# A change to a kernel

A Trainium2 kernel in Tile for eight cores. Each change is traced through the code before it is run; then its result is given, and at the end why.

## The inputs

From the reference program:

~~~python
D_MODEL = 1024
BATCH = 1
SEQ = 1024
DEPTH = 1
CHUNK = 64
N_MIXERS = 2
D_FF = 2816
N_Q_HEADS = 16
N_KV_HEADS = 4
HEAD_DIM = 64
GQA_GROUP = N_Q_HEADS // N_KV_HEADS
Q_DIM = N_Q_HEADS * HEAD_DIM
KV_DIM = N_KV_HEADS * HEAD_DIM
QKV_DIM = Q_DIM + 2 * KV_DIM
WINDOW = 128
WINDOW_CHUNKS = WINDOW // CHUNK
N_PREV_CHUNKS = WINDOW_CHUNKS - 1
KEY_SPAN = WINDOW_CHUNKS * CHUNK
EXPAND = 2
D_INNER = EXPAND * D_MODEL
SSM_HEAD_DIM = 64
SSM_HEADS = D_INNER // SSM_HEAD_DIM
SSM_GROUPS = 8
HEADS_PER_GROUP = SSM_HEADS // SSM_GROUPS
D_STATE = 128
CONV_WIDTH = 4
CONV_DIM = D_INNER + 2 * SSM_GROUPS * D_STATE
IN_PROJ_DIM = D_INNER + CONV_DIM + SSM_HEADS
DT_MIN = 0.001
DT_MAX = 0.1
NORM_EPS = 1e-6
kernel_name = "hybrid_swa_sink_mamba2_macaron"
~~~

The reference program's inputs, by name, type and shape, before any split over the cores:

~~~text
x: bfloat16 [1, 1024, 1024]
ffn1_norm: bfloat16 [1, 1024]
ffn1_w_gate: bfloat16 [1, 1024, 2816]
ffn1_w_up: bfloat16 [1, 1024, 2816]
ffn1_w_down: bfloat16 [1, 2816, 1024]
mix_norm: bfloat16 [1, 1024]
ffn2_norm: bfloat16 [1, 1024]
ffn2_w_gate: bfloat16 [1, 1024, 2816]
ffn2_w_up: bfloat16 [1, 1024, 2816]
ffn2_w_down: bfloat16 [1, 2816, 1024]
attn_w_qkv: bfloat16 [1, 1024, 1536]
attn_b_qkv: bfloat16 [1, 1536]
attn_sinks: bfloat16 [1, 16]
attn_w_o: bfloat16 [1, 1024, 1024]
attn_b_o: bfloat16 [1, 1024]
ssm_w_in: bfloat16 [0, 1024, 6176]
ssm_conv_w: bfloat16 [0, 4, 4096]
ssm_conv_b: bfloat16 [0, 4096]
ssm_dt_bias: bfloat16 [0, 32]
ssm_a_log: bfloat16 [0, 32]
ssm_d: bfloat16 [0, 32]
ssm_norm: bfloat16 [0, 2048]
ssm_w_out: bfloat16 [0, 2048, 1024]
final_norm: bfloat16 [1024]
~~~

## The kernel

This version passes the check below.

~~~python
import numpy as np
import concourse.bass as bass
from concourse import mybir
from concourse.libnrt import (
    PhysicalAddress,
    get_dma_mask_from_physical,
    logical_to_physical_core_id,
)
F32 = mybir.dt.float32
F16 = mybir.dt.float16
BF16 = mybir.dt.bfloat16
ALU = mybir.AluOpType
ACTF = mybir.ActivationFunctionType
AX = mybir.AxisListType
POOL = mybir.EngineType.Pool
ORDERED = {POOL, mybir.EngineType.SP, mybir.EngineType.PE, mybir.EngineType.DVE, mybir.EngineType.Activation}
P = 128
D = 1024
KT = 8
FS = 1408
CH = [256, 384, 384, 384]
CH0 = [0, 256, 640, 1024]
ASCALE = 1.0 / 16.0
def input_shard_spec():
    return {
        "ffn1_w_gate": (None, None, "hbm"),
        "ffn1_w_up": (None, None, "hbm"),
        "ffn1_w_down": (None, "hbm", None),
        "ffn2_w_gate": (None, None, "hbm"),
        "ffn2_w_up": (None, None, "hbm"),
        "ffn2_w_down": (None, "hbm", None),
        "attn_w_o": (None, "hbm", None),
        "attn_sinks": (None, "hbm"),
    }
def kernel(tc, ins, outs):
    nc = tc.nc
    out = outs[0]
    first_np = np.ones((8, P, 3), np.float32)
    first_np[:, :, 1] = 0.0
    first_np[0:2, :, 0] = 0.0
    first_np[0:2, :, 1] = 1.0
    first_np[0:2, 0:64, 2] = 0.5
    first_dram = nc.inline_tensor(first_np, name="first_chunk")
    ident_dram = nc.inline_tensor(np.eye(P, dtype=np.float16), name="ident16")
    from contextlib import ExitStack
    with ExitStack() as es:
        cst = es.enter_context(tc.sbuf_pool(name="cst", bufs=1))
        wp = es.enter_context(tc.sbuf_pool(name="wp", bufs=1))
        ap = es.enter_context(tc.sbuf_pool(name="ap", bufs=1))
        sp = es.enter_context(tc.sbuf_pool(name="sp", bufs=2))
        sgp = es.enter_context(tc.sbuf_pool(name="sgp", bufs=4))
        acc = es.enter_context(tc.psum_pool(name="acc", bufs=6))
        yps = es.enter_context(tc.psum_pool(name="yps", bufs=1))
        es.enter_context(tc.manual_schedule(engines=ORDERED))
        ident = cst.tile([P, P], F16, name="ident")
        rows1 = cst.tile([8, P], BF16, name="rows1")
        stream = []
        def after(d, other, reason):
            tc.add_manual_dep(
                d.ins, other.ins.name, mybir.DependencyInfo(mybir.DependencyClass.Sync, mybir.DependencyReason.DATA), reason=reason
            )
        held = []
        def release(n, gate=None):
            for i in range(min(n, len(held))):
                wload(*held.pop(0), gate=gate if i == 0 else None)
        def hold(dst, src, depth=3):
            held.append((dst, src, depth))
        def wload(dst, src, depth=3, gate=None):
            d = nc.sync.dma_start(out=dst, in_=src)
            if len(stream) >= depth:
                after(d, stream[-depth], "short weight queue")
            if gate is not None:
                after(d, gate, "the exchange goes first")
            stream.append(d)
        direct = wload
        pids = [nc.scalar.partition_id()]
        x_sb = [ap.tile([P, D], BF16, name=f"x{b}") for b in range(2)]
        def load_x(b, sl):
            q, pid = (nc.scalar, nc.sync)[b], pids[b]
            q.dma_start(out=x_sb[b][:, sl], in_=ins["x"][0][bass.ds((pid // 2) * P + b * 512, P), sl])
        H = [slice(0, 512), slice(512, 1024)]
        PIECES = [slice(0, 384), slice(384, 768), slice(768, 1024)]
        for sl in H:
            load_x(0, sl)
        nc.scalar.preload_act_table(ACTF.Exp)
        def load_gu(n, c, depth=3):
            wload = direct if n == 1 else hold
            wg = wp.tile([P, KT, CH[c]], BF16, name=f"wg_{n}_{c}", tag=f"wg{c}")
            wu = wp.tile([P, KT, CH[c]], BF16, name=f"wu_{n}_{c}", tag=f"wu{c}")
            ks = 4 if c == 0 else 2
            for k in range(0, KT, ks):
                for t, s in ((wg, "gate"), (wu, "up")):
                    src = ins[f"ffn{n}_w_{s}"][0].rearrange("(k p) f -> p k f", p=P)
                    wload(t[:, k : k + ks, :], src[:, k : k + ks, CH0[c] : CH0[c] + CH[c]], depth)
                    if n == 1 and c == 0 and k == 0 and s == "gate":
                        nc.sync.dma_start(out=ident[:], in_=ident_dram[:])
                        nc.sync.dma_start(out=rows1[:], in_=ins["ffn1_norm"][0].rearrange("(k p) -> k p", p=P))
                        pids.append(nc.sync.partition_id())
                if n == 1 and c == 0 and k == 0:
                    load_x(1, slice(0, 1024))
            return wg, wu
        def load_wd(n, depth=3):
            wload = direct if n == 1 else hold
            tiles = [wp.tile([P, 2 if f < 10 else 1, D], BF16, name=f"wd_{n}_{f}", tag=f"wd{f}") for f in range(0, 11, 2)]
            src = ins[f"ffn{n}_w_down"][0].rearrange("(k p) d -> p k d", p=P)
            for p, sl in enumerate(PIECES):
                for i, t in enumerate(tiles):
                    wload(t[:, :, sl], src[:, 2 * i : min(2 * i + 2, 11), sl], depth + (0, 0, 2)[p])
            return [tiles[f // 2][:, f % 2, :] for f in range(11)]
        gu1 = [load_gu(1, c, 5) for c in range(4)]
        wd1 = load_wd(1, 5)
        hb_s = pids[1] % 2
        wqkv = ins["attn_w_qkv"][0].rearrange("(k p) f -> p k f", p=P)
        wk = wp.tile([P, KT, P], BF16, name="wk")
        wv = wp.tile([P, KT, P], BF16, name="wv")
        wq = wp.tile([P, KT, 512], BF16, name="wq")
        wo = wp.tile([P, 4, D], BF16, name="wo")
        boB = cst.tile([P, D], BF16, name="boB")
        fnB = cst.tile([P, D], BF16, name="fnB")
        def load_k(k, gate=None):
            wload(wk[:, k : k + 4, :], wqkv[:, k : k + 4, bass.ds(hb_s * 128 + 1024, 128)], 7, gate)
        load_k(0)
        wosrc = ins["attn_w_o"][0].rearrange("(k p) d -> p k d", p=P)
        def load_attn(gate):
            for k in (0, 4):
                wload(wv[:, k : k + 4, :], wqkv[:, k : k + 4, bass.ds(hb_s * 128 + 1280, 128)], 4, gate=None if k else gate)
            for j in (0, 256):
                for k in (0, 4):
                    wload(wq[:, k : k + 4, j : j + 256], wqkv[:, k : k + 4, bass.ds(hb_s * 512 + j, 256)], 4)
            wload(boB[:], ins["attn_b_o"][:, :].to_broadcast([P, D]), 4)
            wload(wo[:, 0, :], wosrc[:, 0, :], 4)
        def load_wo(gate):
            for k in range(1, 4):
                wload(wo[:, k, :], wosrc[:, k, :], 4, gate=gate if k == 1 else None)
        def load_ffn2():
            gu = [load_gu(2, c) for c in range(4)]
            wd = load_wd(2)
            hold(fnB[:], ins["final_norm"][None, :].to_broadcast([P, D]))
            return gu, wd
        warm_w = cst.tile([P, 512], BF16, name="warm_w")
        nc.vector.memset(warm_w[:], 0.0)
        def keep_warm(n):
            wps = acc.tile([P, 512], F32, name="wps", tag="acc")
            for i in range(n):
                nc.tensor.matmul(wps[:], warm_w[:, 0:P], warm_w[:], start=True, stop=True)
        keep_warm(5)
        ident_b = cst.tile([P, P], BF16, name="ident_b")
        nc.vector.tensor_copy(ident_b[:], ident[:])
        mhalf = cst.tile([P, 1], F32, name="mhalf")
        nc.vector.memset(mhalf[:], -0.5)
        cols = cst.tile([P, 32], F32, name="cols")
        cols1 = cst.tile([P, 8], F32, name="cols1")
        cols_ps = acc.tile([P, 32], BF16, name="cols_ps", tag="acc")
        nc.tensor.transpose(cols_ps[:, 0:8], rows1[:], ident_b[0:8, 0:8])
        nc.vector.tensor_copy(cols1[:], cols_ps[:, 0:8])
        keep_warm(8)
        rows = cst.tile([32, P], BF16, name="rows")
        bvB = cst.tile([P, P], BF16, name="bvB")
        sinkB = cst.tile([P, 8], BF16, name="sinkB")
        first = cst.tile([P, 3], F32, name="first")
        k_own = cst.tile([P, 2, 64], F16, name="k_own")
        nsink = cst.tile([P, 2, 2, 2], F32, name="nsink")
        sinkf = cst.tile([P, 2, 2, 2], F32, name="sinkf")
        def load_consts():
            pid_g = nc.gpsimd.partition_id()
            hb_g = pid_g % 2
            bq = ins["attn_b_qkv"]
            nc.gpsimd.memset(rows[:], 0.0)
            nc.gpsimd.dma_start(out=rows[8:16, :], in_=ins["mix_norm"][0].rearrange("(k p) -> k p", p=P))
            nc.gpsimd.dma_start(out=rows[16:24, :], in_=ins["ffn2_norm"][0].rearrange("(k p) -> k p", p=P))
            nc.gpsimd.dma_start(out=rows[0:4, :], in_=bq[0][bass.ds(hb_g * 512, 512)].rearrange("(k p) -> k p", p=P))
            nc.gpsimd.dma_start(out=rows[4:5, :], in_=bq[:, bass.ds(hb_g * 128 + 1024, 128)])
            nc.gpsimd.dma_start(out=bvB[:], in_=bq[:, bass.ds(hb_g * 128 + 1280, 128)].to_broadcast([P, P]))
            nc.gpsimd.dma_start(out=sinkB[:], in_=ins["attn_sinks"][:, :].to_broadcast([P, 8]))
            nc.gpsimd.dma_start(out=first[:], in_=first_dram[bass.ds(pid_g, 1), :, :].rearrange("o p c -> (o p) c"))
        def prep_consts():
            cps = acc.tile([P, 32], BF16, name="cps", tag="acc")
            nc.tensor.transpose(cps[:, 0:24], rows[0:24, :], ident_b[0:24, 0:24])
            nc.vector.tensor_copy(cols[:, 0:24], cps[:, 0:24])
            for h in range(2):
                src = sinkB[:, 4 * h : 4 * h + 4].rearrange("p (j e) -> p e j", e=2)
                nc.vector.tensor_scalar(nsink[:, h], src, -1.0, None, op0=ALU.mult)
                nc.vector.tensor_copy(sinkf[:, h], src)
        def square_act(x, ss, add):
            junk = sp.tile([P, 512], F16, name="junk", tag="junk")
            nc.scalar.activation(junk[:, 0 : x.shape[-1]], x, ACTF.Square, scale=1.0 / 32.0, accum_out=ss)
            if add:
                nc.gpsimd.tensor_scalar(ss, ss, add, None, op0=ALU.add)
        def square_dve(x, ss, init):
            junk = sp.tile([P, 512], F16, name="junkv", tag="junkv")
            nc.vector.tensor_tensor_reduce(junk[:, 0 : x.shape[-1]], x, x, 1.0 / 1024.0, init, ALU.mult, ALU.add, ss)
        def rstd_of(ss):
            r = sp.tile([P, 1], F32, name="rstd", tag="rstd")
            nc.gpsimd.tensor_tensor(r[:], ss, mhalf[:], op=ALU.pow)
            return r
        KORD = [0, 1, 5, 2, 3, 4, 6, 7]
        def normalize(x_t, r):
            hn = sp.tile([P, D], F16, name="hn", tag="hn")
            nc.vector.tensor_scalar(hn[:, 0:256], x_t[:, 0:256], r[:], None, op0=ALU.mult)
            nc.vector.tensor_scalar(hn[:, 256:640], x_t[:, 256:640], r[:], None, op0=ALU.mult)
            nc.scalar.activation(hn[:, 640:1024], x_t[:, 640:1024], ACTF.Copy, scale=r[:])
            return hn
        def to_T(hn, wc, widx, dst, order=((0, 2), (5, 3), (2, 3))):
            for a, n in order:
                tp = acc.tile([P, n, P], F16, name="tp", tag="acc")
                for k in range(n):
                    nc.tensor.transpose(tp[:, k, :], hn[:, (a + k) * P : (a + k + 1) * P], ident[:])
                if a < 5:
                    nc.vector.tensor_tensor(
                        dst[:, a : a + n, :], tp[:], wc[:, widx + a : widx + a + n].unsqueeze(2).to_broadcast([P, n, P]), op=ALU.mult
                    )
                else:
                    for k in range(n):
                        nc.scalar.activation(dst[:, a + k, :], tp[:, k, :], ACTF.Copy, scale=wc[:, widx + a + k : widx + a + k + 1])
        CI = [(c, fi) for c in range(4) for fi in range(CH[c] // P)]
        def gate_up_mm(wgu, fs, hT, units=None, gu=None):
            n = len(fs)
            if gu is None:
                gu = acc.tile([P, 2, n, P], F32, name="gu", tag="acc")
            for j, i in units or [(j, i) for i in range(n) for j in range(2)]:
                c, fi = CI[fs[i]]
                for k in KORD:
                    nc.tensor.matmul(
                        gu[:, j, i, :], wgu[c][j][:, k, fi * P : (fi + 1) * P], hT[:, k, :], start=(k == KORD[0]), stop=(k == KORD[-1])
                    )
            return gu
        def silu(gu, n):
            th = sgp.tile([P, 2, P], F32, name="th", tag="th")
            nc.scalar.activation(th[:, 0:n], gu[:, 0], ACTF.Tanh, scale=0.5)
            vv = sgp.tile([P, 2, P], F32, name="vv", tag="vv")
            nc.vector.scalar_tensor_tensor(vv[:, 0:n], th[:, 0:n], 1.0, gu[:, 0], op0=ALU.add, op1=ALU.mult)
            return vv
        def times_up(gu, vv, fs, act):
            n = len(fs)
            nc.vector.scalar_tensor_tensor(act[:, fs[0] : fs[0] + n, :], gu[:, 1], 0.5 * ASCALE, vv[:, 0:n], op0=ALU.mult, op1=ALU.mult)
        def gate_up_act(gu, fs, act):
            times_up(gu, silu(gu, len(fs)), fs, act)
        def gate_up(wgu, fs, hT, act):
            gate_up_act(gate_up_mm(wgu, fs, hT), fs, act)
        def new_y(own_banks=True):
            if own_banks:
                return [yps.tile([P, 384], F32, name="y0", tag="y0"), yps.tile([P, 384], F32, name="y1", tag="y1"), None]
            return [None, None, None]
        def y_tile(y, i):
            if y[i] is None:
                y[i] = acc.tile([P, PIECES[i].stop - PIECES[i].start], F32, name=f"y{i}", tag="acc")
            return y[i]
        def down(y, i, act, wd, fs=range(11)):
            y_tile(y, i)
            for f in fs:
                nc.tensor.matmul(y[i][:], act[:, f, :], wd[f][:, PIECES[i]], start=(f == 0), stop=(f == 10))
        class Exchange:
            def __init__(self, key, y, base, mul):
                self.key, self.y, self.base, self.mul = key, y, base, mul
                self.ys = sp.tile([P, D], F16, name="ys", tag="ys")
                self.xr = sp.tile([P, D], F32, name="xr", tag="xr")
                self.xn = ap.tile([P, D], F32, name="xn%d%d" % key, tag="x%d%d" % (key[0] % 2, key[1]))
                self.ss = sp.tile([P, 3], F32, name="ss", tag="ss3")
            def evict(self, i, eng):
                sl = PIECES[i]
                if eng is nc.scalar:
                    return nc.scalar.activation(self.ys[:, sl], self.y[i][:], ACTF.Copy, scale=self.mul)
                return nc.vector.tensor_scalar(self.ys[:, sl], self.y[i][:], self.mul, None, op0=ALU.mult)
            def send(self, pieces=range(3)):
                dst = yrecv[self.key]
                for arm in arms():
                    pa = phys(arm, (arm.logical % 8) ^ 1)
                    for i in pieces:
                        sl = PIECES[i]
                        cc.remote_dma(
                            dst[:, sl],
                            self.ys[:, sl],
                            remote_sem=sem_y[self.key][i],
                            pid=pa.pnc,
                            routing_id=pa.rid,
                            dma_engine_mask=mask_of(arm, pa),
                        )
            def base_add(self, i):
                sl = PIECES[i]
                nc.vector.scalar_tensor_tensor(self.xr[:, sl], self.y[i][:], self.mul, self.base[:, sl], op0=ALU.mult, op1=ALU.add)
            def base_add_pool(self, i):
                sl = PIECES[i]
                nc.gpsimd.tensor_tensor(self.xr[:, sl], self.ys[:, sl], self.base[:, sl], op=ALU.add)
            def merge(self, i):
                sl = PIECES[i]
                dst = yrecv[self.key]
                cc.wait_inc(sem_y[self.key][i], 16, acquire=[dst[:, sl]])
                nc.vector.tensor_tensor(self.xn[:, sl], dst[:, sl], self.xr[:, sl], op=ALU.add)
            def square(self, i):
                sl, ss = PIECES[i], self.ss
                if i < 2:
                    square_act(self.xn[:, sl], ss[:, i : i + 1], (1e-6, None)[i])
                else:
                    square_dve(self.xn[:, sl], ss[:, 2:3], ss[:, 0:1])
            def first(self):
                self.evict(0, nc.scalar)
                self.base_add(0)
            def second(self, merge0=True):
                last = self.evict(1, nc.scalar)
                if merge0:
                    self.merge(0)
                self.base_add(1)
                return last
            def third(self):
                self.evict(2, nc.scalar)
                self.send()
                self.base_add(2)
            def rest(self, merge0=False):
                if merge0:
                    self.merge(0)
                self.square(0)
                for i in (1, 2):
                    self.merge(i)
                    self.square(i)
            def rstd(self):
                ss = self.ss
                nc.gpsimd.tensor_tensor(ss[:, 2:3], ss[:, 2:3], ss[:, 1:2], op=ALU.add)
                return rstd_of(ss[:, 2:3])
        MF = 0.5 / ASCALE
        hT1 = [ap.tile([P, KT, P], F16, name=f"hT1_{b}") for b in range(2)]
        act1 = [ap.tile([P, 11, P], F16, name=f"act1_{b}", tag=f"act{b}") for b in range(2)]
        ss = [sp.tile([P, 2], F32, name="ss", tag="ss") for b in range(2)]
        square_act(x_sb[0][:, 0:512], ss[0][:, 0:1], 1e-6)
        square_dve(x_sb[0][:, 512:1024], ss[0][:, 1:2], ss[0][:, 0:1])
        r0 = rstd_of(ss[0][:, 1:2])
        hn0 = normalize(x_sb[0], r0)
        square_act(x_sb[1][:, 0:512], ss[1][:, 0:1], 1e-6)
        to_T(hn0, cols1, 0, hT1[0], ((0, 2), (2, 3), (5, 3)))
        square_dve(x_sb[1][:, 512:1024], ss[1][:, 1:2], ss[1][:, 0:1])
        r1 = rstd_of(ss[1][:, 1:2])
        gus = [gate_up_mm(gu1, (0,), hT1[0])]
        hn1 = normalize(x_sb[1], r1)
        gus.append(gate_up_mm(gu1, (1,), hT1[0]))
        to_T(hn1, cols1, 0, hT1[1], ((0, 2), (2, 3), (5, 3)))
        for f in range(2):
            gate_up_act(gus[f], (f,), act1[0])
        load_consts()
        yrecv = {(s, b): ap.tile([P, D], F16, name=f"yr_{s}_{b}") for s in (1, 2, 3) for b in range(2)}
        hx_recv = [ap.tile([P, 2, P], F16, name=f"hx_recv{b}") for b in range(2)]
        hx_send = [ap.tile([P, 2, P], F16, name=f"hx_send{b}") for b in range(2)]
        gath = [ap.tile([P, 3, D], (BF16, F16)[b], name=f"gath{b}") for b in range(2)]
        gath_r = ap.tile([P, 3], F32, name="gath_r")
        for b in range(2):
            nc.gpsimd.memset(hx_send[b][0:64, 1, :], 0.0)
            nc.gpsimd.memset(gath[b][:], 0.0)
        nc.gpsimd.memset(gath_r[:], 0.0)
        cc = es.enter_context(
            tc.collective(
                replica_groups=[list(range(8))],
                shared_outs=[t[:] for t in yrecv.values()] + [h[:] for h in hx_recv] + [g[:] for g in gath] + [gath_r[:]],
                sems=24,
            )
        )
        sem_y = {k: cc.sems[3 * i : 3 * i + 3] for i, k in enumerate(yrecv)}
        sem_h = cc.sems[18:20]
        sem_g = [[cc.sems[20]] * 3, cc.sems[21:24]]
        def phys(arm, r):
            base = arm.logical - arm.logical % 8
            return PhysicalAddress.from_phys(logical_to_physical_core_id(base + r, arm.node_id_4, trn_type="TRN2"))
        def mask_of(arm, pa):
            return get_dma_mask_from_physical(arm.pa.phys, pa.phys)
        def mask8(arm, pa):
            m = mask_of(arm, pa)
            return sum(1 << i for i in [i for i in range(16) if m >> i & 1][:8])
        def arms():
            return tc.SwitchCoreId([POOL], n=512)
        def halo_send(b):
            for arm in arms():
                rk = arm.logical % 8
                pa = phys(arm, (rk + 2) % 8)
                m = mask8(arm, pa)
                if rk < 6:
                    cc.remote_dma(hx_recv[b][:], hx_send[b][:], remote_sem=sem_h[b], pid=pa.pnc, routing_id=pa.rid, dma_engine_mask=m)
                elif b == 0:
                    for o in range(2):
                        cc.remote_dma(hx_recv[o][:], hx_send[0][:], remote_sem=sem_h[o], pid=pa.pnc, routing_id=pa.rid, dma_engine_mask=m)
        qT = [ap.tile([P, 4, P], F16, name=f"qT{b}") for b in range(2)]
        kT = [ap.tile([P, 2, 192], F16, name=f"kT{b}") for b in range(2)]
        vP = [[ap.tile([P, P], F16, name=f"vP{b}{i}") for i in range(2)] for b in range(2)]
        hT2 = [ap.tile([P, KT, P], F16, name=f"hT2_{b}") for b in range(2)]
        def kv(b):
            h = hT2[b]
            kp = acc.tile([P, P], F32, name="kp", tag="acc")
            vp = acc.tile([P, P], F32, name="vp", tag="acc")
            for k in KORD:
                nc.tensor.matmul(kp[:], wk[:, k, :], h[:, k, :], start=(k == KORD[0]), stop=(k == KORD[-1]))
            for k in KORD:
                nc.tensor.matmul(vp[:], h[:, k, :], wv[:, k, :], start=(k == KORD[0]), stop=(k == KORD[-1]))
            lo, hi = slice(0, 64), slice(64, 128)
            nc.vector.tensor_scalar(kT[b][lo, 0, 64:192], kp[lo, :], cols[lo, 4:5], None, op0=ALU.add)
            nc.vector.tensor_scalar(kT[b][hi, 1, 64:192], kp[hi, :], cols[hi, 4:5], None, op0=ALU.add)
            nc.vector.tensor_copy(kT[b][hi, 0, 64:192], kT[b][lo, 0, 64:192])
            nc.vector.tensor_copy(kT[b][lo, 1, 64:192], kT[b][hi, 1, 64:192])
            nc.vector.tensor_tensor(hx_send[b][64:128, 1, :], vp[64:128, :], bvB[64:128, :], op=ALU.add)
            last = nc.vector.tensor_copy(hx_send[b][:, 0, :].rearrange("p (v t) -> p v t", v=2), kT[b][:, :, 128:192])
            halo_send(b)
            return vp, last
        def keep_own(b):
            if b == 0:
                nc.vector.tensor_scalar(k_own[:], kT[b][:, :, 64:128], first[:, 1:2], None, op0=ALU.mult)
        def v_pairs(b, vp):
            nc.vector.tensor_tensor(vP[b][1][:], vp[:], bvB[:], op=ALU.add)
            nc.vector.tensor_tensor(vP[b][0][64:128, :], vp[0:64, :], bvB[0:64, :], op=ALU.add)
        def q_proj(b, split=True, before_last=None):
            h = hT2[b]
            for jp in range(2):
                qp = acc.tile([P, 2, P], F32, name="qp", tag="acc")
                for j in range(2):
                    if jp + j == 2 and before_last is not None:
                        before_last()
                    for k in KORD:
                        nc.tensor.matmul(
                            qp[:, j, :], wq[:, k, (2 * jp + j) * P : (2 * jp + j + 1) * P], h[:, k, :], start=(k == KORD[0]), stop=(k == KORD[-1])
                        )
                for j in (2 * jp, 2 * jp + 1):
                    if jp == 0 or not split:
                        nc.scalar.activation(qT[b][:, j, :], qp[:, j - 2 * jp, :], ACTF.Identity, bias=cols[:, j : j + 1])
                    else:
                        nc.vector.tensor_scalar(qT[b][:, j, :], qp[:, j - 2, :], cols[:, j : j + 1], None, op0=ALU.add)
        def halo_k(b):
            cc.wait_inc(sem_h[b], 8, acquire=[hx_recv[b][:]])
            hk = hx_recv[b][:, 0, :].rearrange("p (v t) -> p v t", v=2)
            if b == 0:
                nc.vector.scalar_tensor_tensor(kT[b][:, :, 0:64], hk, first[:, 0:1], k_own[:], op0=ALU.mult, op1=ALU.add)
            else:
                nc.vector.tensor_copy(kT[b][:, :, 0:64], hk)
        def halo_v(b):
            if b == 0:
                nc.vector.tensor_scalar(vP[b][0][0:64, :], hx_recv[b][64:128, 1, :], first[64:128, 0:1], None, op0=ALU.mult)
            else:
                nc.vector.tensor_copy(vP[b][0][0:64, :], hx_recv[b][64:128, 1, :])
        def scores(b, h):
            sc = [acc.tile([P, 2, P], F32, name=f"sc{h}0", tag="acc"), yps.tile([P, 2, P], F32, name=f"sc{h}1", tag=f"y{h}")]
            for i in (1, 0):
                for e in range(2):
                    rs = slice(e * 64, e * 64 + 64)
                    for j in range(2):
                        nc.tensor.matmul(
                            sc[e][i * 64 : i * 64 + 64, j, :],
                            qT[b][rs, 2 * h + j, i * 64 : i * 64 + 64],
                            kT[b][rs, h, i * 64 : i * 64 + P],
                            start=True,
                            stop=True,
                        )
            return sc
        def softmax_tiles():
            pr = sp.tile([P, 2, 4, P], F16, name="pr", tag="pr")
            return [pr] + [sp.tile([P, 2, 4], F32, name=n, tag=n) for n in ("mx", "nm", "sm", "st", "ri")]
        def row_max(sc, sfx, h):
            pr, mx, nm, sm, st, ri = sfx
            sk = [t[:, h].rearrange("p e j -> p (e j)") for t in (nsink, sinkf)]
            for e in range(2):
                t = slice(2 * e, 2 * e + 2)
                nc.vector.tensor_reduce(mx[:, h, t], sc[e][:], axis=AX.X, op=ALU.max)
                nc.vector.scalar_tensor_tensor(nm[:, h, t], mx[:, h, t], -0.125, sk[0][:, t], op0=ALU.mult, op1=ALU.min)
            nc.vector.tensor_tensor(st[:, h], nm[:, h], sk[1], op=ALU.add)
        def exps(sc, sfx, h, ns=range(4)):
            pr, mx, nm, sm, st, ri = sfx
            for n in ns:
                nc.scalar.activation(
                    pr[:, h, n, :], sc[n // 2][:, n % 2, :], ACTF.Exp, bias=nm[:, h, n : n + 1], scale=0.125, accum_out=sm[:, h, n : n + 1]
                )
                if n == 1:
                    nc.scalar.activation(st[:, h], st[:, h], ACTF.Exp)
        def softmax_scale(sfx, h, b):
            pr, mx, nm, sm, st, ri = sfx
            if b == 0:
                nc.vector.scalar_tensor_tensor(ri[:, h], sm[:, h], first[:, 2:3], st[:, h], op0=ALU.mult, op1=ALU.add)
            else:
                nc.vector.tensor_tensor(ri[:, h], sm[:, h], st[:, h], op=ALU.add)
            nc.vector.reciprocal(ri[:, h], ri[:, h])
            for n in range(4):
                nc.vector.tensor_scalar(pr[:, h, n, :], pr[:, h, n, :], ri[:, h, n : n + 1], None, op0=ALU.mult)
        def p_transpose(pr, pt, h):
            for lo in (0, 2):
                pt_ps = acc.tile([P, 2, P], F16, name="pt_ps", tag="acc")
                for k in range(2):
                    nc.tensor.transpose(pt_ps[:, k, :], pr[:, h, lo + k, :], ident[:])
                if lo == 0 or h == 0:
                    nc.scalar.activation(pt[:, h, lo : lo + 2], pt_ps[:], ACTF.Copy)
                else:
                    nc.vector.tensor_copy(pt[:, h, 2:4], pt_ps[:])
        def pv(b, pt, h, oT):
            op = acc.tile([P, 2, P], F32, name="op", tag="acc")
            for e in range(2):
                for j in range(2):
                    for i in range(2):
                        nc.tensor.matmul(
                            op[e * 64 : e * 64 + 64, j, i * 64 : i * 64 + 64],
                            vP[b][i][:, h * 64 : h * 64 + 64],
                            pt[:, h, 2 * e + j, i * 64 : i * 64 + 64],
                            start=True,
                            stop=True,
                        )
            nc.scalar.activation(oT[:, 2 * h : 2 * h + 2], op[:], ACTF.Copy)
        def w_o(y, i, oT, h):
            y_tile(y, i)
            for j in (2 * h, 2 * h + 1):
                nc.tensor.matmul(y[i][:], oT[:, j, :], wo[:, j, PIECES[i]], start=(j == 0), stop=(j == 3))
        def add_bo(x):
            nc.gpsimd.tensor_tensor(x[:], x[:], boB[:], op=ALU.add)
        out_v = out[0].rearrange("(b g p) d -> b p g d", b=2, p=P)
        def final0(ex):
            xf = sp.tile([P, D], F32, name="xf", tag="xr")
            fo = ap.tile([P, D], BF16, name="fo0")
            for sl in PIECES:
                nc.vector.tensor_tensor(xf[:, sl], ex.xn[:, sl], fnB[:, sl], op=ALU.mult)
            r = ex.rstd()
            nc.vector.tensor_scalar(fo[:, 0:640], xf[:, 0:640], r[:], None, op0=ALU.mult)
            nc.scalar.activation(fo[:, 640:1024], xf[:, 640:1024], ACTF.Copy, scale=r[:])
            for arm in arms():
                rk = arm.logical % 8
                pa = phys(arm, 0)
                sl = H[rk % 2]
                if rk // 2 > 0:
                    cc.remote_dma(
                        gath[0][:, rk // 2 - 1, sl],
                        fo[:, sl],
                        remote_sem=sem_g[0][0],
                        pid=pa.pnc,
                        routing_id=pa.rid,
                        dma_engine_mask=mask8(arm, pa),
                    )
                if rk == 0:
                    cc.wait_inc(sem_g[0][0], 48, acquire=[gath[0][:]])
            nc.sync.dma_start(out=out_v[0][:, 0, :], in_=fo[:])
            nc.sync.dma_start(out=out_v[0][:, 1:4, :], in_=gath[0][:])
        xf1 = sp.tile([P, D], F16, name="xf1", tag="ys")
        def to_rank0(arm, dst, src):
            pa = phys(arm, 0)
            cc.remote_dma(
                dst,
                src,
                remote_sem=sem_g[1][arm.logical % 8 // 2 - 1],
                pid=pa.pnc,
                routing_id=pa.rid,
                dma_engine_mask=mask8(arm, pa),
            )
        def gain1(ex, i):
            sl = PIECES[i]
            nc.vector.tensor_tensor(xf1[:, sl], ex.xn[:, sl], fnB[:, sl], op=ALU.mult)
        def send_rows(half, pieces):
            for arm in arms():
                g = arm.logical % 8 // 2
                if g > 0 and arm.logical % 2 == half:
                    for i in pieces:
                        to_rank0(arm, gath[1][:, g - 1, PIECES[i]], xf1[:, PIECES[i]])
        def final1(r):
            fo = ap.tile([P, 4, D], BF16, name="fo1")
            for arm in arms():
                g = arm.logical % 8 // 2
                if g > 0 and arm.logical % 2 == 0:
                    to_rank0(arm, gath_r[:, g - 1 : g], r[:])
                if arm.logical % 8 == 0:
                    for i in range(3):
                        cc.wait_inc(sem_g[1][i], 32, acquire=[gath[1][:, i, :], gath_r[:, i : i + 1]])
            nc.vector.tensor_scalar(fo[:, 0, 0:640], xf1[:, 0:640], r[:], None, op0=ALU.mult)
            nc.scalar.activation(fo[:, 0, 640:1024], xf1[:, 640:1024], ACTF.Copy, scale=r[:])
            nc.sync.dma_start(out=out_v[1][:, 0, :], in_=fo[:, 0, :])
            for g in range(1, 4):
                nc.vector.tensor_scalar(fo[:, g, 0:800], gath[1][:, g - 1, 0:800], gath_r[:, g - 1 : g], None, op0=ALU.mult)
                nc.scalar.activation(fo[:, g, 800:1024], gath[1][:, g - 1, 800:1024], ACTF.Copy, scale=gath_r[:, g - 1 : g])
                nc.sync.dma_start(out=out_v[1][:, g, :], in_=fo[:, g, :])
        def g1(b, *fs):
            gate_up(gu1, fs, hT1[b], act1[b])
        g1(1, 0, 1)
        g1(0, 2, 3)
        g1(0, 4)
        g1(1, 2)
        g1(0, 5, 6)
        prep_consts()
        g1(1, 3)
        g1(0, 7, 8)
        g1(0, 9)
        g1(0, 10)
        y = new_y()
        ex = Exchange((1, 0), y, x_sb[0], MF)
        down(y, 0, act1[0], wd1)
        ex.first()
        ex.send((0,))
        gu4 = gate_up_mm(gu1, (4,), hT1[1], [(0, 0)])
        down(y, 1, act1[0], wd1)
        load_k(4, ex.evict(1, nc.scalar))
        ex.send((1,))
        ex.base_add(1)
        ex.merge(0)
        down(y, 2, act1[0], wd1)
        last = ex.evict(2, nc.scalar)
        ex.send((2,))
        load_attn(last)
        ex.square(0)
        ex.base_add(2)
        ex.merge(1)
        ex.square(1)
        ex.merge(2)
        ex.square(2)
        gate_up_mm(gu1, (4,), hT1[1], [(1, 0)], gu4)
        gu56 = gate_up_mm(gu1, (5, 6), hT1[1])
        r = ex.rstd()
        vv56 = silu(gu56, 2)
        hn = normalize(ex.xn, r)
        gu78 = gate_up_mm(gu1, (7, 8), hT1[1], [(0, 0), (1, 0)])
        to_T(hn, cols, 8, hT2[0])
        gate_up_act(gu4, (4,), act1[1])
        times_up(gu56, vv56, (5, 6), act1[1])
        gate_up_mm(gu1, (7, 8), hT1[1], [(0, 1)], gu78)
        x1 = [ex.xn, None]
        vp, last = kv(0)
        load_wo(last)
        gu2, wd2 = load_ffn2()
        release(8)
        keep_own(0)
        q_proj(0, False)
        gate_up_mm(gu1, (7, 8), hT1[1], [(1, 1)], gu78)
        v_pairs(0, vp)
        halo_k(0)
        halo_v(0)
        add_bo(x1[0])
        sfx = softmax_tiles()
        sc0 = scores(0, 0)
        row_max(sc0, sfx, 0)
        sc1 = scores(0, 1)
        row_max(sc1, sfx, 1)
        exps(sc0, sfx, 0)
        gu9x = gate_up_mm(gu1, (9, 10), hT1[1], [(0, 0), (1, 0), (0, 1)])
        softmax_scale(sfx, 0, 0)
        exps(sc1, sfx, 1)
        softmax_scale(sfx, 1, 0)
        vv78 = silu(gu78, 2)
        y = new_y()
        ex11 = Exchange((1, 1), y, x_sb[1], MF)
        down(y, 0, act1[1], wd1, range(0, 7))
        pt = sp.tile([P, 2, 4, P], F16, name="pt", tag="pt")
        oT = sp.tile([P, 4, P], F16, name="oT", tag="oT")
        p_transpose(sfx[0], pt, 0)
        gate_up_mm(gu1, (9, 10), hT1[1], [(1, 1)], gu9x)
        pv(0, pt, 0, oT)
        p_transpose(sfx[0], pt, 1)
        y2 = new_y(False)
        ex20 = Exchange((2, 0), y2, x1[0], 1.0)
        times_up(gu78, vv78, (7, 8), act1[1])
        gate_up_act(gu9x, (9, 10), act1[1])
        w_o(y2, 0, oT, 0)
        pv(0, pt, 1, oT)
        w_o(y2, 1, oT, 0)
        w_o(y2, 2, oT, 0)
        w_o(y2, 0, oT, 1)
        release(99, ex20.evict(0, nc.scalar))
        w_o(y2, 1, oT, 1)
        ex20.evict(1, nc.scalar)
        w_o(y2, 2, oT, 1)
        ex20.evict(2, nc.scalar)
        ex20.send()
        ex20.base_add_pool(2)
        ex20.base_add(0)
        ex20.base_add(1)
        down(y, 0, act1[1], wd1, range(7, 11))
        ex11.evict(0, nc.scalar)
        ex11.send((0,))
        down(y, 1, act1[1], wd1)
        for i in range(3):
            ex20.merge(i)
            ex20.square(i)
        r = ex20.rstd()
        ex11.evict(1, nc.scalar)
        ex11.send((1,))
        hn = normalize(ex20.xn, r)
        ex11.base_add_pool(0)
        ex11.base_add_pool(1)
        down(y, 2, act1[1], wd1)
        ex11.evict(2, nc.scalar)
        ex11.send((2,))
        hT3 = [ap.tile([P, KT, P], F16, name=f"hT3_{b}", tag=f"hT2_{b}") for b in range(2)]
        act2 = [ap.tile([P, 11, P], F16, name=f"act2_{b}", tag=f"act{b}") for b in range(2)]
        to_T(hn, cols, 16, hT3[0])
        ex11.base_add(2)
        def g2(b, *fs):
            gate_up(gu2, fs, hT3[b], act2[b])
        for i in range(3):
            ex11.merge(i)
            ex11.square(i)
        gu01 = gate_up_mm(gu2, (0, 1), hT3[0])
        r = ex11.rstd()
        hn = normalize(ex11.xn, r)
        gate_up_act(gu01, (0, 1), act2[0])
        x1[1] = ex11.xn
        gu23 = gate_up_mm(gu2, (2, 3), hT3[0], [(0, 0), (1, 0), (0, 1)])
        to_T(hn, cols, 8, hT2[1])
        gate_up_mm(gu2, (2, 3), hT3[0], [(1, 1)], gu23)
        gate_up_act(gu23, (2, 3), act2[0])
        gu4 = gate_up_mm(gu2, (4,), hT3[0])
        vp, _ = kv(1)
        gate_up_act(gu4, (4,), act2[0])
        gu5 = gate_up_mm(gu2, (5,), hT3[0])
        gate_up_act(gu5, (5,), act2[0])
        q_proj(1, False)
        v_pairs(1, vp)
        halo_k(1)
        halo_v(1)
        add_bo(x1[1])
        sfx = softmax_tiles()
        sc0 = scores(1, 0)
        row_max(sc0, sfx, 0)
        sc1 = scores(1, 1)
        row_max(sc1, sfx, 1)
        exps(sc0, sfx, 0)
        gu67 = gate_up_mm(gu2, (6, 7), hT3[0])
        softmax_scale(sfx, 0, 1)
        exps(sc1, sfx, 1)
        gu8 = gate_up_mm(gu2, (8,), hT3[0])
        softmax_scale(sfx, 1, 1)
        y = new_y()
        ex30 = Exchange((3, 0), y, ex20.xn, MF)
        down(y, 0, act2[0], wd2, range(0, 3))
        pt = sp.tile([P, 2, 4, P], F16, name="pt", tag="pt")
        oT = sp.tile([P, 4, P], F16, name="oT", tag="oT")
        p_transpose(sfx[0], pt, 0)
        down(y, 0, act2[0], wd2, range(3, 6))
        pv(1, pt, 0, oT)
        p_transpose(sfx[0], pt, 1)
        gate_up_act(gu67, (6, 7), act2[0])
        gate_up_act(gu8, (8,), act2[0])
        y2 = new_y(False)
        ex21 = Exchange((2, 1), y2, x1[1], 1.0)
        w_o(y2, 0, oT, 0)
        pv(1, pt, 1, oT)
        w_o(y2, 1, oT, 0)
        w_o(y2, 2, oT, 0)
        w_o(y2, 0, oT, 1)
        ex21.evict(0, nc.scalar)
        w_o(y2, 1, oT, 1)
        ex21.evict(1, nc.scalar)
        w_o(y2, 2, oT, 1)
        ex21.evict(2, nc.scalar)
        ex21.send()
        gu9 = gate_up_mm(gu2, (9,), hT3[0])
        ex21.base_add_pool(2)
        ex21.base_add(0)
        ex21.base_add(1)
        gate_up_act(gu9, (9,), act2[0])
        gu10 = gate_up_mm(gu2, (10,), hT3[0])
        for i in range(3):
            ex21.merge(i)
            ex21.square(i)
        gate_up_act(gu10, (10,), act2[0])
        r = ex21.rstd()
        down(y, 0, act2[0], wd2, range(6, 10))
        down(y, 1, act2[0], wd2, range(10))
        down(y, 0, act2[0], wd2, (10,))
        down(y, 1, act2[0], wd2, (10,))
        hn = normalize(ex21.xn, r)
        ex30.evict(0, nc.scalar)
        ex30.send((0,))
        ex30.base_add(0)
        down(y, 2, act2[0], wd2, range(4))
        to_T(hn, cols, 16, hT3[1])
        down(y, 2, act2[0], wd2, range(4, 11))
        ex30.evict(1, nc.scalar)
        ex30.base_add(1)
        ex30.evict(2, nc.scalar)
        ex30.send((1, 2))
        ex30.base_add(2)
        g2(1, 0, 1)
        for i in range(3):
            ex30.merge(i)
            ex30.square(i)
        g2(1, 2, 3)
        final0(ex30)
        g2(1, 4, 5)
        g2(1, 6, 7)
        g2(1, 8, 9)
        g2(1, 10)
        y = new_y()
        ex31 = Exchange((3, 1), y, ex21.xn, MF)
        down(y, 0, act2[1], wd2)
        ex31.first()
        ex31.send((0,))
        down(y, 1, act2[1], wd2)
        ex31.merge(0)
        ex31.evict(1, nc.scalar)
        ex31.send((1,))
        ex31.base_add(1)
        down(y, 2, act2[1], wd2)
        gain1(ex31, 0)
        ex31.evict(2, nc.scalar)
        ex31.send((2,))
        ex31.square(0)
        send_rows(0, (0,))
        ex31.merge(1)
        ex31.square(1)
        ex31.base_add(2)
        gain1(ex31, 1)
        ex31.merge(2)
        ex31.square(2)
        gain1(ex31, 2)
        send_rows(1, (1, 2))
        final1(ex31.rstd())
~~~

## The check

Each version is built for the chip and then run in the instruction-level simulator with its race detector on. The run must end, and the outputs must be finite and agree with the reference within bounds. A version can fail by a data race, a semaphore race, a deadlock, NaN or inf, wrong values, a read of memory that it has not written, or a refusal by the build. The simulator fills memory that was never written with NaN and refuses most reads of bytes that still belong to an earlier tile. Tile gives a tile its slot at its first write; tiles of one tag take their slots in the order in which the code first writes them, while other ready work may be reordered; a deadlock over slots is found when the kernel is built.

## Change 1, to the kernel above

~~~diff
--- before.py
+++ after.py
@@ -181,17 +181,15 @@
                 src = sinkB[:, 4 * h : 4 * h + 4].rearrange("p (j e) -> p e j", e=2)
                 nc.vector.tensor_scalar(nsink[:, h], src, -1.0, None, op0=ALU.mult)
                 nc.vector.tensor_copy(sinkf[:, h], src)
-        def square_act(x, ss, add):
+        def square_act(x, ss):
             junk = sp.tile([P, 512], F16, name="junk", tag="junk")
             nc.scalar.activation(junk[:, 0 : x.shape[-1]], x, ACTF.Square, scale=1.0 / 32.0, accum_out=ss)
-            if add:
-                nc.gpsimd.tensor_scalar(ss, ss, add, None, op0=ALU.add)
         def square_dve(x, ss, init):
             junk = sp.tile([P, 512], F16, name="junkv", tag="junkv")
             nc.vector.tensor_tensor_reduce(junk[:, 0 : x.shape[-1]], x, x, 1.0 / 1024.0, init, ALU.mult, ALU.add, ss)
-        def rstd_of(ss):
+        def rstd_of(ssa, ssb):
             r = sp.tile([P, 1], F32, name="rstd", tag="rstd")
-            nc.gpsimd.tensor_tensor(r[:], ss, mhalf[:], op=ALU.pow)
+            nc.gpsimd.scalar_tensor_tensor(r[:], ssa, ssb, mhalf[:], op0=ALU.add, op1=ALU.pow)
             return r
         KORD = [0, 1, 5, 2, 3, 4, 6, 7]
         def normalize(x_t, r):
@@ -224,9 +222,12 @@
                         gu[:, j, i, :], wgu[c][j][:, k, fi * P : (fi + 1) * P], hT[:, k, :], start=(k == KORD[0]), stop=(k == KORD[-1])
                     )
             return gu
-        def silu(gu, n):
+        def tanh(gu, n):
             th = sgp.tile([P, 2, P], F32, name="th", tag="th")
             nc.scalar.activation(th[:, 0:n], gu[:, 0], ACTF.Tanh, scale=0.5)
+            return th
+        def silu(gu, n, th=None):
+            th = tanh(gu, n) if th is None else th
             vv = sgp.tile([P, 2, P], F32, name="vv", tag="vv")
             nc.vector.scalar_tensor_tensor(vv[:, 0:n], th[:, 0:n], 1.0, gu[:, 0], op0=ALU.add, op1=ALU.mult)
             return vv
@@ -289,7 +290,9 @@
             def square(self, i):
                 sl, ss = PIECES[i], self.ss
                 if i < 2:
-                    square_act(self.xn[:, sl], ss[:, i : i + 1], (1e-6, None)[i])
+                    square_act(self.xn[:, sl], ss[:, i : i + 1])
+                    if i == 0:
+                        nc.gpsimd.tensor_scalar(ss[:, 0:1], ss[:, 0:1], 1e-6, None, op0=ALU.add)
                 else:
                     square_dve(self.xn[:, sl], ss[:, 2:3], ss[:, 0:1])
             def first(self):
@@ -313,21 +316,19 @@
                     self.merge(i)
                     self.square(i)
             def rstd(self):
-                ss = self.ss
-                nc.gpsimd.tensor_tensor(ss[:, 2:3], ss[:, 2:3], ss[:, 1:2], op=ALU.add)
-                return rstd_of(ss[:, 2:3])
+                return rstd_of(self.ss[:, 2:3], self.ss[:, 1:2])
         MF = 0.5 / ASCALE
         hT1 = [ap.tile([P, KT, P], F16, name=f"hT1_{b}") for b in range(2)]
         act1 = [ap.tile([P, 11, P], F16, name=f"act1_{b}", tag=f"act{b}") for b in range(2)]
         ss = [sp.tile([P, 2], F32, name="ss", tag="ss") for b in range(2)]
-        square_act(x_sb[0][:, 0:512], ss[0][:, 0:1], 1e-6)
-        square_dve(x_sb[0][:, 512:1024], ss[0][:, 1:2], ss[0][:, 0:1])
-        r0 = rstd_of(ss[0][:, 1:2])
+        square_act(x_sb[0][:, 0:512], ss[0][:, 0:1])
+        square_dve(x_sb[0][:, 512:1024], ss[0][:, 1:2], 1e-6)
+        r0 = rstd_of(ss[0][:, 1:2], ss[0][:, 0:1])
         hn0 = normalize(x_sb[0], r0)
-        square_act(x_sb[1][:, 0:512], ss[1][:, 0:1], 1e-6)
+        square_act(x_sb[1][:, 0:512], ss[1][:, 0:1])
         to_T(hn0, cols1, 0, hT1[0], ((0, 2), (2, 3), (5, 3)))
-        square_dve(x_sb[1][:, 512:1024], ss[1][:, 1:2], ss[1][:, 0:1])
-        r1 = rstd_of(ss[1][:, 1:2])
+        square_dve(x_sb[1][:, 512:1024], ss[1][:, 1:2], 1e-6)
+        r1 = rstd_of(ss[1][:, 1:2], ss[1][:, 0:1])
         gus = [gate_up_mm(gu1, (0,), hT1[0])]
         hn1 = normalize(x_sb[1], r1)
         gus.append(gate_up_mm(gu1, (1,), hT1[0]))
@@ -595,50 +596,50 @@
         ex.merge(2)
         ex.square(2)
         gate_up_mm(gu1, (4,), hT1[1], [(1, 0)], gu4)
+        gate_up_act(gu4, (4,), act1[1])
         gu56 = gate_up_mm(gu1, (5, 6), hT1[1])
         r = ex.rstd()
-        vv56 = silu(gu56, 2)
+        th56 = tanh(gu56, 2)
         hn = normalize(ex.xn, r)
         gu78 = gate_up_mm(gu1, (7, 8), hT1[1], [(0, 0), (1, 0)])
         to_T(hn, cols, 8, hT2[0])
-        gate_up_act(gu4, (4,), act1[1])
-        times_up(gu56, vv56, (5, 6), act1[1])
+        times_up(gu56, silu(gu56, 2, th56), (5, 6), act1[1])
         gate_up_mm(gu1, (7, 8), hT1[1], [(0, 1)], gu78)
         x1 = [ex.xn, None]
         vp, last = kv(0)
         load_wo(last)
         gu2, wd2 = load_ffn2()
         release(8)
+        gate_up_mm(gu1, (7, 8), hT1[1], [(1, 1)], gu78)
         keep_own(0)
+        gate_up_act(gu78, (7, 8), act1[1])
         q_proj(0, False)
-        gate_up_mm(gu1, (7, 8), hT1[1], [(1, 1)], gu78)
-        v_pairs(0, vp)
         halo_k(0)
-        halo_v(0)
         add_bo(x1[0])
         sfx = softmax_tiles()
         sc0 = scores(0, 0)
         row_max(sc0, sfx, 0)
+        gu9x = gate_up_mm(gu1, (9, 10), hT1[1], [(0, 0), (1, 0)])
         sc1 = scores(0, 1)
         row_max(sc1, sfx, 1)
         exps(sc0, sfx, 0)
-        gu9x = gate_up_mm(gu1, (9, 10), hT1[1], [(0, 0), (1, 0), (0, 1)])
+        v_pairs(0, vp)
+        halo_v(0)
+        gate_up_mm(gu1, (9, 10), hT1[1], [(0, 1), (1, 1)], gu9x)
         softmax_scale(sfx, 0, 0)
         exps(sc1, sfx, 1)
         softmax_scale(sfx, 1, 0)
-        vv78 = silu(gu78, 2)
         y = new_y()
         ex11 = Exchange((1, 1), y, x_sb[1], MF)
         down(y, 0, act1[1], wd1, range(0, 7))
         pt = sp.tile([P, 2, 4, P], F16, name="pt", tag="pt")
         oT = sp.tile([P, 4, P], F16, name="oT", tag="oT")
         p_transpose(sfx[0], pt, 0)
-        gate_up_mm(gu1, (9, 10), hT1[1], [(1, 1)], gu9x)
+        down(y, 0, act1[1], wd1, range(7, 9))
         pv(0, pt, 0, oT)
         p_transpose(sfx[0], pt, 1)
         y2 = new_y(False)
         ex20 = Exchange((2, 0), y2, x1[0], 1.0)
-        times_up(gu78, vv78, (7, 8), act1[1])
         gate_up_act(gu9x, (9, 10), act1[1])
         w_o(y2, 0, oT, 0)
         pv(0, pt, 1, oT)
@@ -654,7 +655,7 @@
         ex20.base_add_pool(2)
         ex20.base_add(0)
         ex20.base_add(1)
-        down(y, 0, act1[1], wd1, range(7, 11))
+        down(y, 0, act1[1], wd1, range(9, 11))
         ex11.evict(0, nc.scalar)
         ex11.send((0,))
         down(y, 1, act1[1], wd1)
~~~

### Trace

1. The hunks, in order.
 - `square_act` loses `add` and its Pool add. `rstd_of` takes two columns and issues `nc.gpsimd.scalar_tensor_tensor(r[:], ssa, ssb, mhalf[:], op0=ALU.add, op1=ALU.pow)`.
 - `silu` is split into `tanh` (tag `th`, 4 slots) and an optional `th` argument.
 - `Exchange.square` adds 1e-6 itself for i == 0. `Exchange.rstd` drops its Pool add.
 - The two opening norms pass 1e-6 as `init` to `square_dve`.
 - The block-1 schedule changes: `gu4` is activated earlier, `vv56` is formed after `to_T`, and the last `gu78` unit and its activation move before `q_proj`. `v_pairs` and `halo_v` move after `exps(sc0...)`, `gu9x` is split 2+2, and `down` on y0 is cut 0..6, 7..8, 9..10. Tags: `acc` (6), `y0`, `y1`, `th`, `vv`.

2. Opening norm. `square_act` writes ss[:,0:1] as the sum of (x/32)² over 512 columns, which is x²/1024. `square_dve` writes ss[:,1:2] as 1e-6 plus the other 512 columns. `init` was a column before and is now a float, in the position next to the float 1/1024; the Trainium skill allows an immediate or a [P,1] operand as a scalar on this engine. Then (ss1 + ss0) ^ -0.5 has the epsilon once. Both columns are written before the Pool reads them, and Tile draws those edges.

3. Exchange norm. `square(0)` writes ss0 on ScalarE, then Pool adds 1e-6 in place. `square(1)` writes ss1 without epsilon, as formerly with `None`. `square(2)` starts from ss0, so ss2 = ss0 + 1e-6 + piece 2. `rstd` forms (ss2 + ss1) ^ -0.5: three pieces, one epsilon. Every caller of `rstd_of` and `square_act` has the new signature: the two opening norms and the class. `final0` and `final1` reach it through `ex.rstd()`.

4. Is the new Pool instruction legal? Operands are [P,1] F32 in SBUF: in0, a pointer scalar ssb, and `mhalf` as in1. No PSUM is touched, all start at partition 0, and shapes agree. Pool already runs `pow` in `tensor_tensor` and `add` in `tensor_scalar` here. The Trainium skill does not say whether this fused form is accepted on GpSimd; no printed line refuses it. This remains a residual build risk.

5. Pool hazards: could a Q7 core read another core's partitions? Each core works on its own 16 partitions, and the old add-then-pow pair has become one instruction. The neighbour that writes ss0 is followed by DVE through a tracked dependency. Nothing opens here.

6. `th56`. `tanh(gu56, 2)` writes th[:,0:2] from gu[:,0]. After `to_T`, `silu(gu56, 2, th56)` skips a second tanh and forms vv, then `times_up` writes act1[1] slots 5 and 6. Only one other `th` user, `gu4`, precedes it, against four slots. `gate_up_act(gu4,...)` runs after both of its units: (0,0) earlier and (1,0) directly above. Written before read.

7. `acc` slots, in the PE's code order. At `gu56`, `gu4` and the third y piece have had their readers issued, so 1 is live. `gu78` makes 2. Each `tp` makes at most 3 until read, or 5 if all three `tp` tiles linger. After `times_up`, `gu56` goes. In `kv`: `gu78`, `kp`, `vp`, 3 live. `gate_up_act(gu78...)` frees `gu78`. `q_proj`: `vp` plus up to two `qp`, 3.

8. Does holding `vp` longer exhaust the six slots? `vp` is now read after `exps(sc0)`. Live at the first `gu9x` write: `vp`, `sc00`, `gu9x` = 3; at `sc10`, 4. The other score tiles use `y0` and `y1`, whose earlier tiles were read by `evict` and `base_add` long before. `v_pairs` on DVE follows `halo_k` and both `row_max` calls, which need only PE work already issued. No PE tile first written before `v_pairs` needs `vp`'s slot. Later: `gu9x`, two `pt_ps`, `op`, up to 4; `gate_up_act(gu9x...)` frees it before three `y2` pieces and the second `op`. No cycle.

9. Could the remote halo close a cross-core cycle? `halo_send(0)` sits inside `kv`, ahead of `halo_k`'s `cc.wait_inc(sem_h[b], 8, ...)`, and its data come from DVE work in `kv`. Moving `v_pairs` behind the wait delays no send. Wait count and acquire are unchanged. `halo_v` reads hx_recv after that same acquire.

10. Who writes vP before `pv`? `v_pairs` writes vP[0][1] and rows 64:128 of vP[0][0]; `halo_v` writes rows 0:64. Both precede `pv(0, pt, 0, oT)` in code. `bvB` and `first` are loaded earlier.

11. PSUM flags. `gu78` units finish in order (0,0), (1,0), (0,1), (1,1), each an eight-matmul group closed before the next starts in the bank. `gu9x` gets (0,0), (1,0), then (0,1), (1,1) into the same tile: all four quarters. The Trainium skill says a first matmul clears bits, not data, over the bank, so completed quarters keep their values; intervening `sc1` matmuls use other banks.

12. `down` on y0: f 0..6, 7..8, 9..10 gives all eleven, with start at 0 and stop at 10, in its own bank. Slots 7 and 8 come from `gate_up_act(gu78...)`, earlier. Slots 9 and 10 come from `gate_up_act(gu9x...)`, before the last call. The interleaved `pv` and transposes go to `acc` banks.

13. Weight stream. `release(8)` queues ffn2 chunk 0 and half of chunk 1; the old chunk 1 holds f 2..4, whose last reader, `gu4` unit (1,0), is already issued. `release(99)` comes after all `gu9x` units; its wd tiles wait for later `down` matmuls, which depend on nothing behind them on the SP queue.

14. Weighing. Arithmetic, slots, semaphores and written-before-read all close. The riskiest new access is the longer-held `vp`, closed by at most four live `acc` tiles before `v_pairs(0, vp)`. What remains is build acceptance of the fused Pool instruction, against which nothing printed speaks. The forecast is a pass.

Verdict before the run: it passes the check (chance of passing: 77 in 100).

### Result

The version was refused by the build.

~~~text
ValueError: I-242: Engine Pool is invalid for TensorScalarPtr instruction. Must be DVE. A scalar_tensor_tensor runs only on the Vector engine (DVE), and the compiler refuses the program. Use nc.vector.scalar_tensor_tensor
~~~

## Trying a fix

The message names the instruction and engine: a `scalar_tensor_tensor`, built as TensorScalarPtr, was given Pool and may run only on DVE. The only such call on `nc.gpsimd` is the line that the change put into `rstd_of`; all the other `scalar_tensor_tensor` calls are on `nc.vector`. Step 4 of the trace left this acceptance open as a build risk. A repair can form (ssa + ssb) ^ -0.5 with instructions that Pool accepts. The passing kernel already ran `nc.gpsimd.tensor_tensor` with `ALU.add` and with `ALU.pow` on [P, 1] columns, so the sum goes into `r` and the power follows in place. Mending `rstd_of` serves the two opening norms and `Exchange.rstd` alike, and keeps both new signatures. Moving the call to DVE would also try `pow` on an engine where no printed line uses it.

~~~diff
--- before.py
+++ after.py
@@ -190,5 +190,6 @@
         def rstd_of(ssa, ssb):
             r = sp.tile([P, 1], F32, name="rstd", tag="rstd")
-            nc.gpsimd.scalar_tensor_tensor(r[:], ssa, ssb, mhalf[:], op0=ALU.add, op1=ALU.pow)
+            nc.gpsimd.tensor_tensor(r[:], ssa, ssb, op=ALU.add)
+            nc.gpsimd.tensor_tensor(r[:], r[:], mhalf[:], op=ALU.pow)
             return r
         KORD = [0, 1, 5, 2, 3, 4, 6, 7]
~~~

Both lines use a Pool form that the passing kernel builds, and the epsilon still enters once. The power reads what the same Q7 core wrote for its own 16 partitions, and Tile tracks the edge on `r`. No tile or slot is added. The later `vp` still leaves at most four live `acc` tiles before `v_pairs`. The remaining risk is a fault hidden by the refusal, such as the float `init` of `tensor_tensor_reduce`; it looks small. Chance of passing: 90 in 100.

The patched version passed the check.

The run confirms that two Pool `tensor_tensor` calls build and pass, and that no second fault was hidden; the patched version was not run on a chip. The patch cures the fault for the check. It gives up the single fused Pool instruction and keeps the moved epsilon, the new signatures and the new schedule. The message also offers the fused call on `nc.vector`, which no run tested with `pow`.

## Why change 1 failed

The builder's engine rule decides the case, and it comes from the message: the fused form belongs to the Vector engine, whatever its operations and operands. Before the change these lines were safe because the add and the power were separate Pool instructions of simpler forms. Every call of `rstd_of` issues the same form, so no reordering of the schedule avoids the refusal.

On a chip. The build refuses this version, so no program exists and nothing reaches a chip.

The trace in hindsight. Step 4 reached the right line but left it as "a residual build risk", and step 14 turned that into a pass. Legality was inferred from `pow` in `tensor_tensor` and `add` in `tensor_scalar`, which are other instructions; that no printed line refused the form settled nothing. The print gave a hint, not proof: every `scalar_tensor_tensor` of the passing kernel is on `nc.vector`.

Two other slips do not bear on the result. Step 8 says that `halo_k` and both `row_max` calls "need only PE work already issued", but `halo_k` also reads `hx_recv`, so its read waits for the halo from another core; that halo is sent inside `kv`, before anything that `v_pairs` produces, so no cycle follows. Step 6 says "Only one other `th` user, `gu4`, precedes it", but the two opening `gate_up_act` calls and every earlier `g1` call also write tiles of that tag. Their readers come earlier in the code, so the four slots still suffice. The counts of steps 7, 8 and 13 stand, and the passing run of the patched version agrees with them.

To carry over. When a change fuses two Pool operations into one `scalar_tensor_tensor`, check the fused instruction form itself against the engine, because Pool accepting `tensor_tensor` and `tensor_scalar` with the same operations does not cover it. The build accepts this form only on the Vector engine.
